# A change to a kernel

A Trainium2 kernel in raw Bass. Each change is traced through the code before it is run; then its result is given, and at the end why.

## The inputs

From the reference program:

~~~python
D_MODEL = 1024
BATCH = 1
SEQ = 1024
DEPTH = 2
GRID_W = 64
CTX_LEN = 256
ROPE_THETA = 10000.0
Q_BLOCK = 128
EPS = 1e-6
HALF_WIDTH = D_MODEL // 2
A_HEAD_DIM = 64
A_HEADS = HALF_WIDTH // A_HEAD_DIM
A_KV_HEADS = 2
A_WIDTH = A_HEADS * A_HEAD_DIM
A_KV_WIDTH = A_KV_HEADS * A_HEAD_DIM
B_HEAD_DIM = 128
B_HEADS = HALF_WIDTH // B_HEAD_DIM
B_WIDTH = B_HEADS * B_HEAD_DIM
B_CONV = 3
B_CHUNK = 128
IN_EVEN = A_WIDTH + 2 * A_KV_WIDTH + 4 * B_WIDTH + 4 * B_HEADS
MIX_EVEN = A_WIDTH + B_WIDTH
C_HEAD_DIM = 64
C_V_DIM = 2 * C_HEAD_DIM
C_HEADS = HALF_WIDTH // C_V_DIM
C_WIDTH = C_HEADS * C_V_DIM
D_HEADS = 4
D_Q_LORA = 256
D_KV_LORA = 128
D_NOPE = 64
D_ROPE = 32
D_V_DIM = HALF_WIDTH // D_HEADS
D_WIDTH = D_HEADS * D_V_DIM
IN_ODD = 3 * C_WIDTH + D_Q_LORA + D_KV_LORA + D_ROPE
MIX_ODD = C_WIDTH + D_WIDTH
N_EXPERTS = 32
N_GROUPS = 4
TOP_K = 2
D_EXPERT = 512
MOE_BLOCK = 128
kernel_name = "hybrid_gqa_mlstm_diffattn_mla_moe_prefix_dit"
~~~

The reference program's inputs, by name, type and shape:

~~~text
x: float32 [1, 1024, 1024]
c: float32 [1, 1024]
ctx: float32 [1, 256, 1024]
c_ctx: float32 [1024]
w_ada: float32 [2, 1024, 6144]
b_ada: float32 [2, 6144]
g_mix: float32 [2, 1024]
g_ffn: float32 [2, 1024]
e_w_in: float32 [1, 1024, 2832]
e_w_out: float32 [1, 1024, 1024]
e_g_q: float32 [1, 64]
e_g_k: float32 [1, 64]
e_conv_w: float32 [1, 3, 1024]
e_conv_b: float32 [1, 1024]
e_b_gates: float32 [1, 16]
e_g_h: float32 [1, 512]
o_w_in: float32 [1, 1024, 1952]
o_w_out: float32 [1, 1024, 1024]
o_g_qc: float32 [1, 64]
o_g_kc: float32 [1, 64]
o_lam: float32 [1, 4, 64]
o_g_sub: float32 [1, 128]
o_g_cq: float32 [1, 256]
o_w_uq: float32 [1, 256, 384]
o_g_ckv: float32 [1, 128]
o_w_ukv: float32 [1, 128, 768]
o_g_qd: float32 [1, 96]
o_g_kd: float32 [1, 96]
w_router: float32 [1024, 32]
b_router: float32 [32]
w1: float32 [2, 32, 1024, 512]
w3: float32 [2, 32, 1024, 512]
w2: float32 [2, 32, 512, 1024]
~~~

## The kernel

This version passes the check below. Parts that the changes do not touch are left out, as marked.

~~~python
import math
from contextlib import ExitStack
import numpy as np
import concourse.bass as bass
from concourse import mybir
F32 = mybir.dt.float32
I32 = mybir.dt.int32
U32 = mybir.dt.uint32
F32R = mybir.dt.float32r
ALU = mybir.AluOpType
ACT = mybir.ActivationFunctionType
AX = mybir.AxisListType
P = 128
D = 1024
KD = D // P
# ... lines 16 to 90 left out
        mm = pe.matmul(ps[:, (at + m) * 2:(at + m) * 2 + 2], row[:, m * P:(m + 1) * P], L.pick[:, :], start=True, stop=True)
# ... lines 92 to 104 left out
def modulation(nc, g, A, L):
    with nc.cleanup_on_exit():
# ... lines 107 to 123 left out
        with nc.Block() as block:
# ... lines 125 to 144 left out
            def _(pe):
                pe.wait_ge(const_in, 16)
                pe.wait_ge(vec_in, 16 * 7)
                pe.transpose(ps_cols[:, 0:COLS_A], rows_a[:, :], g.ident[0:COLS_A, 0:COLS_A])
                pe.transpose(ps_cols[:, 128:128 + COLS_B], rows_b[:, :], g.ident[0:COLS_B, 0:COLS_B]).then_inc(turned, 1)
# ... lines 150 to 163 left out
            def _(act):
                act.wait_ge(c.sem, 3)
                act.activation(th[:, :], g.cols[:, 0:2 * KD], ACT.Tanh, scale=0.5).then_inc(tanh_done, 1)
                for q in range(EARLY):
# ... lines 168 to 170 left out
                    act.copy(mrow[:, q % 2, :], ps_mod[:, q % 2, :]).then_inc(row_out, 1)
# ... lines 172 to 176 left out
            def _(dve):
# ... lines 178 to 181 left out
                dve.tensor_tensor(L.pick[:, :], g.ident[:, 0:2], g.ident[:, 32:34], ALU.add).then_inc(*c.up())
                dve.wait_ge(*c.now())
                dve.tensor_tensor(L.pick[:, :], L.pick[:, :], g.ident[:, 64:66], ALU.add).then_inc(*c.up())
                dve.wait_ge(*c.now())
                dve.tensor_tensor(L.pick[:, :], L.pick[:, :], g.ident[:, 96:98], ALU.add).then_inc(picked, 1)
# ... lines 187 to 245 left out
def even_project(nc, g, A, L):
    QK = AW + AKW
    Z0, V0 = W_Z, W_V
    with nc.cleanup_on_exit():
        w, x = L.w, L.x
        hT = nc.alloc_sbuf_tensor("hT", [P, 2, KD, P], F32)
        S = Shared()
        qk = nc.alloc_sbuf_tensor("qk", [P, QK], F32)
        S.sq = nc.alloc_sbuf_tensor("sq", [P, QK], F32)
        S.nrm = nc.alloc_sbuf_tensor("nrm", [P, QK], F32)
        qkr = S.sq
        S.ra = nc.alloc_sbuf_tensor("ra", [P, AH + AKV, AD // 2], F32)
        S.rb = nc.alloc_sbuf_tensor("rb", [P, AH + AKV, AD // 2], F32)
        vo = nc.alloc_sbuf_tensor("vo", [P, 2 * BW], F32)
        S.ss = nc.alloc_sbuf_tensor("hn_ss", [P, 16], F32)
        S.r = nc.alloc_sbuf_tensor("hn_r", [P, 16], F32)
        S.s1 = nc.alloc_sbuf_tensor("hn_s1", [P, 16], F32)
        S.s2 = nc.alloc_sbuf_tensor("hn_s2", [P, 16], F32)
# ... lines 264 to 278 left out
        with nc.Block() as block:
# ... lines 280 to 296 left out
            def _(pe):
                pe.sem_inc(qt_done, 1)
                def transposes(i, h):
# ... lines 300 to 303 left out
                    for half in range(2):
                        for k in range(4 * half, 4 * half + 4):
                            mm = pe.transpose(ps_ab[:, h, half, (k % 4) * P:(k % 4) * P + P], x[:, h, k * P:(k + 1) * P], g.ident)
                        mm.then_inc(t_done, 1)
                def rows(i, h, groups):
                    pe.wait_ge(h_act, i * 2 + h + 1)
                    pe.wait_ge(h_dve, i * 2 + h + 1)
                    for n in groups:
# ... lines 312 to 318 left out
                        for k in range(KD):
                            mm = pe.matmul(ps_r[:, n, 0:cols[1] - cols[0]], hT[:, h, k, :], w[:, k, cols[0]:cols[1]],
                                           start=k == 0, stop=k == KD - 1)
                        mm.then_inc(r_done, 1)
                def channels(i, h):
                    if place_of(i, h)[0]:
                        pe.wait_ge(L.w_in[2], 16)
                    for half in range(2):
                        for cc in range(4 * half, 4 * half + 4):
                            for k in range(KD):
                                mm = pe.matmul(ps_ab[:, h, half, (cc % 4) * P:(cc % 4) * P + P], w[:, k, Z0 + cc * P:Z0 + (cc + 1) * P],
                                               hT[:, h, k, :], start=k == 0, stop=k == KD - 1)
                        mm.then_inc(z_done, 1)
                def turn_qk(i, h):
# ... lines 333 to 337 left out
                    for j in range(4):
                        pe.transpose(ps_ab[:, h, 0, j * P:(j + 1) * P], qkr[:, j * P:(j + 1) * P], g.ident)
                    pe.transpose(ps_ab[:, h, 1, 0:P], qkr[:, AW:AW + P], g.ident).then_inc(qt_done, 1)
# ... lines 341 to 354 left out
            def _(act):
                act.sem_inc(r_act, 3)
# ... lines 357 to 363 left out
                def modulate(i, h):
                    act.wait_ge(t_done, i * 4 + 2 * h + 1)
                    for k in range(4):
                        gain, shift = modulation_of(g, 0, i, h, k)
                        m = act.activation(hT[:, h, k, :], ps_ab[:, h, 0, k * P:(k + 1) * P], ACT.Identity, scale=gain, bias=shift)
                    m.then_inc(h_act, 1)
                def rows_out(i, h):
                    act.wait_ge(r_done, i * 8 + 4 * h + 1)
                    act.wait_ge(qk_ready, i * 2 + h + 1)
                    act.copy(qk[:, 0:AW].rearrange("p (h k d) -> p k h d", k=AKV, d=AD),
                             ps_r[:, 0, :].rearrange("p (k h d) -> p k h d", k=AKV, d=AD)).then_inc(r_act, 1)
                def v_out(i, h):
                    act.wait_ge(r_done, i * 8 + 4 * h + 3)
                    act.wait_ge(vo_out, i * 32 + 16 * h + 16)
                    act.copy(vo[:, 0:BW], ps_r[:, 2, :]).then_inc(r_act, 1)
# ... lines 379 to 383 left out
                def channels_out(i, h):
                    act.wait_ge(z_done, i * 4 + 2 * h + 1)
                    act.copy(L.zT[:, 0:4, bass.ds(i * 256 + h * P, P)],
                             ps_ab[:, h, 0, :].rearrange("p (a n) -> p a n", n=P)).then_inc(z_act, 1)
                def q_out(i, h):
                    act.wait_ge(qt_done, i * 2 + h + 2)
                    act.copy(L.qT[:, :, bass.ds(i * 256 + h * P, P)],
                             ps_ab[:, h, 0, :].rearrange("p (a n) -> p a n", n=P)).then_inc(qt_act, 1)
                act.sem_inc(vo_out, 16)
                act.sem_inc(qk_ready, 1)
# ... lines 394 to 405 left out
                act.sem_inc(x_sq, 2)
# ... lines 407 to 411 left out
            def _(dve):
                dve.sem_inc(r_dve, 1)
# ... lines 414 to 419 left out
                def modulate(i, h):
                    dve.wait_ge(t_done, i * 4 + 2 * h + 2)
                    for k in range(4, 8):
                        gain, shift = modulation_of(g, 0, i, h, k)
                        m = dve.tensor_scalar(hT[:, h, k, :], ps_ab[:, h, 1, (k - 4) * P:(k - 3) * P], gain, shift, ALU.mult, ALU.add)
# ... lines 425 to 431 left out
                def norm_rope(i, h):
# ... lines 433 to 441 left out
                    dve.sem_inc(qk_ready, 1)
# ... lines 443 to 460 left out
                dve.sem_inc(xh_ready, 2)
# ... lines 462 to 467 left out
def even_mlstm(nc, g, A, L):
# ... lines 469 to 471 left out
    with nc.cleanup_on_exit():
# ... lines 473 to 528 left out
        with nc.Block() as block:
# ... lines 530 to 558 left out
            def _(pool):
# ... lines 560 to 563 left out
                pool.sem_inc(staged, 20)
# ... lines 565 to 585 left out
            def _(pe):
                pe.sem_inc(c_done, 4)
# ... lines 588 to 601 left out
                pe.transpose(ps_k[:, 1, 0:P], a_col, g.ident).then_inc(gp, 1)
                pe.wait_ge(gd, 2)
                pe.transpose(ps_k[0:1, 0, P:2 * P], m_col[:, 0:1], g.ident).then_inc(gp, 1)
                product(1)
                pe.wait_ge(gd, 3)
                pe.matmul(ps_n[:, 1, 0:1], m_row[0:1, 2, :], g.ident[0:1, 0:1], start=True, stop=True).then_inc(gp, 1)
                turn(0)
                pe.wait_ge(gd, 6)
                pe.transpose(ps_k[:, 1, P:2 * P], mx_row, g.ident).then_inc(gp, 1)
                pe.wait_ge(ga, 2)
                pe.transpose(ps_k[:, 0, 2 * P:3 * P], g_row, g.ident)
                pe.transpose(ps_k[:, 0, 3 * P:4 * P], ai_row, g.ident).then_inc(gp, 1)
                pe.wait_ge(gd, 8)
                pe.matmul(ps_s[:, 0, 0:P], g.ident[:, P - 1:P].to_broadcast([P, P]), ai_col, start=True, stop=True)
                pe.matmul(ps_s[:, 1, 0:P], g.ident[:, 0:1].to_broadcast([P, P]), ai_col, start=True, stop=True).then_inc(gp, 1)
# ... lines 617 to 626 left out
                def keys(u, b):
                    pe.wait_ge(kg_ready, u + 2)
                    for h in range(BH):
                        mm = pe.transpose(ps_k[:, 0, h * P:(h + 1) * P], ks[:, b, h, :], g.ident)
# ... lines 631 to 656 left out
            def _(act):
                act.sem_inc(w_ready, 4)
                act.sem_inc(kg_ready, 2)
                def ada_out(n):
# ... lines 661 to 663 left out
                    act.copy(mrow[:, n % 2, :], ps_c[:, n % 2, :]).then_inc(ada_row, 1)
# ... lines 665 to 699 left out
            def _(dve):
# ... lines 701 to 736 left out
                dve.sem_inc(gd, 1)
# ... lines 738 to 746 left out
                dve.sem_inc(gd, 1)
# ... lines 748 to 757 left out
                dve.sem_inc(tabs_ready, 1)
                def convolve(i, par):
# ... lines 760 to 773 left out
                    dve.sem_inc(conv_out, 1)
# ... lines 775 to 787 left out
                dve.sem_inc(z_ready, 1)
                dve.sem_inc(sw_ready, 2)
                dve.sem_inc(n_done, 2)
                dve.sem_inc(h_out, 2)
                dve.sem_inc(c_out, 4)
# ... lines 793 to 836 left out
def even_attend(nc, g, A, L):
# ... lines 838 to 872 left out
    with nc.cleanup_on_exit():
# ... lines 874 to 881 left out
        ps_t = nc.alloc_psum_tensor("ea_ps_t", [P, 2, 512], F32)
# ... lines 883 to 893 left out
        with nc.Block() as block:
            @block.tensor
            def _(pe):
# ... lines 897 to 906 left out
                def turn(n, i):
# ... lines 908 to 913 left out
                    for m in range(4):
                        kt, kv = 2 * i + m // 2, m % 2
                        mm = pe.transpose(ps_t[:, group % 2, m * P:(m + 1) * P], sx[n % 3][:, kv, kt * P:(kt + 1) * P], g.ident)
                    mm.then_inc(t_done, 1)
                def spread(t):
# ... lines 919 to 921 left out
                    for j in range(NJ):
                        for kv in range(AKV):
                            mm = pe.matmul(ps_t[AD * kv:AD * kv + AD, group % 2, j * P:(j + 1) * P],
                                           inv[:, t % 2, kv * NJ + j:kv * NJ + j + 1].to_broadcast([P, AD]), g.ident, start=True, stop=True)
# ... lines 926 to 957 left out
            def _(act):
# ... lines 959 to 967 left out
                def turn_out(n, i):
# ... lines 969 to 975 left out
                    act.copy(pT[:, t % 2, 2 * i:2 * i + 2, :, j * P:(j + 1) * P],
                             ps_t[:, group % 2, :].rearrange("p (k v q) -> p k v q", k=2, v=AKV)).then_inc(t_act, 1)
                def spread_out(t):
# ... lines 979 to 981 left out
                    act.copy(rb[:, t % 2, :], ps_t[:, r_group[t] % 2, :]).then_inc(t_act, 1)
# ... lines 983 to 993 left out
            def _(dve):
# ... lines 995 to 1011 left out
                def turn_out(n, i):
# ... lines 1013 to 1017 left out
                    dve.tensor_copy(pT[:, t % 2, 2 * i:2 * i + 2, :, j * P:(j + 1) * P],
                                    ps_t[:, group % 2, :].rearrange("p (k v q) -> p k v q", k=2, v=AKV)).then_inc(t_dve, 1)
# ... lines 1020 to 1046 left out
def broadcast_rows(pe, g, ps, col, done):
    for k in range(KD):
        mm = pe.matmul(ps[:, k * P:(k + 1) * P], col[:, k:k + 1].to_broadcast([P, P]), g.ident, start=True, stop=True)
    mm.then_inc(done, 1)
def mix_out(nc, g, A, layer, M, R):
# ... lines 1052 to 1063 left out
    with nc.cleanup_on_exit():
# ... lines 1065 to 1093 left out
        with nc.Block() as block:
# ... lines 1095 to 1144 left out
            def _(pe):
# ... lines 1146 to 1154 left out
                def cat(n):
# ... lines 1156 to 1161 left out
                    for half in range(2 - NH, 2):
                        for k in range(4):
                            mm = pe.transpose(ps_c[:, half, k * P:(k + 1) * P], M.halves[half](tile)[:, k * P:(k + 1) * P], g.ident)
# ... lines 1165 to 1178 left out
                def turn_f(n):
# ... lines 1180 to 1182 left out
                    for half in range(2):
                        for k in range(4 * half, 4 * half + 4):
                            mm = pe.transpose(ps_f[:, half, (k % 4) * P:(k % 4) * P + P], f[:, n % 2, k * P:(k + 1) * P], g.ident)
# ... lines 1186 to 1207 left out
            def _(act):
                for n in range(NROW):
                    act.wait_ge(row_mm, n + 1)
                    act.copy(rows[:, n, :], ps_row[n % 2]).then_inc(row_out, 1)
                def cat_out(n):
                    if n > 1:
                        act.wait_ge(o_done, n - 1)
                    for half in range(2 - NH, 2):
                        act.wait_ge(c_done, NH * n + half + NH - 1)
                        act.copy(cT[:, n % 2, 4 * half:4 * half + 4, :], ps_c[:, half, :].rearrange("p (k t) -> p k t", t=P)).then_inc(c_act, 1)
                def f_out(n):
                    if n:
                        act.wait_ge(r_done, n)
                    for half in range(2):
                        act.wait_ge(f_done, 2 * n + half + 1)
                        act.copy(fT[:, 4 * half:4 * half + 4, :], ps_f[:, half, :].rearrange("p (k t) -> p k t", t=P)).then_inc(f_act, 1)
# ... lines 1224 to 1243 left out
            def _(dve):
# ... lines 1245 to 1247 left out
                for a, b in groups:
# ... lines 1249 to 1258 left out
                    dve.sem_inc(stats, 1)
# ... lines 1260 to 1299 left out
def odd_front(nc, g, A, L, R):
# ... lines 1301 to 1308 left out
    with nc.cleanup_on_exit():
# ... lines 1310 to 1313 left out
        hT = L.scratch[:, 4 * D:6 * D].rearrange("p (b k t) -> p b k t", b=2, t=P)
# ... lines 1315 to 1330 left out
        ps_x = nc.alloc_psum_tensor("of_ps_x", [P, 2, 512], F32)
        bank = {"q": 0, "k": 1, "v": 2, "l": 3}
# ... lines 1333 to 1342 left out
        with nc.Block() as block:
# ... lines 1344 to 1389 left out
            def _(pe):
                for n, (kind, ps) in enumerate(((1, ps_a), (0, ps_x))):
                    broadcast_rows(pe, g, ps[:, :, :].rearrange("p a n -> p (a n)"), g.mod[:, V_G2 * KD:V_G2 * KD + KD, kind], row_mm)
                def turn_x(n):
                    pe.wait_ge(xh_ready, n + 1)
                    if n:
                        pe.wait_ge(h_ready, n)
                        pe.wait_ge(zt_out, n)
                    else:
                        pe.wait_ge(row_out, 2)
                    if n > 1:
                        pe.wait_ge(qt_out, n - 1)
                    for k in range(KD):
                        mm = pe.transpose(ps_a[:, k // 4, (k % 4) * P:(k % 4 + 1) * P], y[:, 0, k * P:(k + 1) * P], g.ident)
                    mm.then_inc(t_done, 1)
                def rows(n, m):
# ... lines 1406 to 1415 left out
                    for k in range(KD):
                        mm = pe.matmul(ps_r[:, bank[m], 0:b - a], hT[:, n % 2, k, :], w[:, k, a:b], start=k == 0, stop=k == KD - 1)
                    mm.then_inc(done[m], 1)
                def turn_qk(n):
                    pe.wait_ge(qkr_ready, n + 1)
                    pe.wait_ge(h_ready, min(n + 2, NT))
                    for half in range(0 if lat(n) else 1, 2):
                        for j in range(4):
                            mm = pe.transpose(ps_a[:, half, j * P:(j + 1) * P], qkr[:, half * CW + j * P:half * CW + (j + 1) * P], g.ident)
                    mm.then_inc(qt_done, 1)
                def turn_lat(n):
# ... lines 1427 to 1430 left out
                    for half in range(0 if lat(n) else 1, 2):
                        for j in range(4):
                            mm = pe.transpose(ps_x[:, half, j * P:(j + 1) * P], qkr2[:, half * DH + j, :], g.ident)
                    mm.then_inc(lt_done, 1)
                def turn_z(n):
# ... lines 1436 to 1438 left out
                    for k in range(0 if lat(n) else 2, 3):
                        mm = pe.transpose(ps_a[:, 0, k * P:(k + 1) * P], zl[:, k * P:(k + 1) * P], g.ident)
                    mm.then_inc(zt_done, 1)
                def up(n):
# ... lines 1443 to 1452 left out
                    for half, ps in enumerate((ps_r[:, bank["k"], 0:KV], ps_x[:, 0, 0:KV])):
                        mm = pe.matmul(ps, zT[:, 2, :], wukv[:, half * KV:(half + 1) * KV], start=True, stop=True)
                    mm.then_inc(u_done, 1)
                turn_x(0)
                for n in range(NT):
# ... lines 1458 to 1467 left out
                    if n + 1 < NT:
                        turn_x(n + 1)
# ... lines 1470 to 1473 left out
            def _(act):
                act.wait_ge(row_mm, 1)
                act.copy(ctx_row, ps_a[:, :, :]).then_inc(row_out, 1)
                act.wait_ge(row_mm, 2)
                act.copy(row, ps_x[:, :, :].rearrange("p a n -> p (a n)")).then_inc(row_out, 1)
# ... lines 1479 to 1484 left out
                def modulate(n):
# ... lines 1486 to 1489 left out
                    for k in range(KD):
                        m = act.activation(hT[:, n % 2, k, :], ps_a[:, k // 4, (k % 4) * P:(k % 4 + 1) * P], ACT.Identity,
                                           scale=g.gain[:, 1, 0, k:k + 1, kind], bias=g.mod[:, 48 + V_SH1 * KD + k:48 + V_SH1 * KD + k + 1, kind])
                    m.then_inc(h_ready, 1)
                def latent_out(n):
# ... lines 1495 to 1499 left out
                    act.copy(zl[:, :], ps_r[:, bank["l"], 0:LZ + DR])
                    act.activation(zj[:, 0:DQL], ps_r[:, bank["l"], 0:DQL], ACT.Square, accum_out=zs[:, 0:1])
                    act.activation(zj[:, DQL:LZ], ps_r[:, bank["l"], DQL:LZ], ACT.Square, accum_out=zs[:, 1:2]).then_inc(out["l"], 1)
                def k_out(n):
# ... lines 1504 to 1506 left out
                    act.copy(qk[:, CW:], ps_r[:, bank["k"], :]).then_inc(out["k"], 1)
                def q_out(n):
                    if lat(n):
                        act.wait_ge(done["q"], lats(n + 1))
                        act.copy(qk[:, 0:CW], ps_r[:, bank["q"], :]).then_inc(out["q"], 1)
# ... lines 1512 to 1517 left out
                def v_out(n):
# ... lines 1519 to 1521 left out
                    act.copy(vst[:, 0:CW], ps_r[:, bank["v"], :]).then_inc(out["v"], 1)
                def turned_qk(n):
                    act.wait_ge(qt_done, n + 1)
                    if lat(n):
                        act.copy(L.qcT[:, :, (n - NTC) * P:(n - NTC + 1) * P], ps_a[:, 0, :].rearrange("p (a n) -> p a n", n=P))
                    act.copy(L.kcT[:, :, n * P:(n + 1) * P], ps_a[:, 1, :].rearrange("p (a n) -> p a n", n=P)).then_inc(qt_out, 1)
                def turned_lat(n):
                    act.wait_ge(lt_done, n + 1)
                    if lat(n):
                        act.copy(L.qdT[:, :, (n - NTC) * P:(n - NTC + 1) * P], ps_x[:, 0, :].rearrange("p (a n) -> p a n", n=P))
                    act.copy(L.kdT[:, :, n * P:(n + 1) * P], ps_x[:, 1, :].rearrange("p (a n) -> p a n", n=P)).then_inc(lt_out, 1)
                def turned_z(n):
# ... lines 1534 to 1537 left out
                    act.copy(zT[:, a:, :], ps_a[:, 0, a * P:3 * P].rearrange("p (k t) -> p k t", t=P)).then_inc(zt_out, 1)
                def up_out(n):
# ... lines 1540 to 1544 left out
                    if lat(n):
                        act.copy(qk2[:, 0:DH, :], ps_r[:, bank["l"], 0:QW].rearrange("p (n d) -> p n d", d=DK))
                    for half, ps in enumerate((ps_r[:, bank["k"], 0:KV], ps_x[:, 0, 0:KV])):
                        kv = ps.rearrange("p (n d) -> p n d", d=DN + DV)
                        act.copy(qk2[:, DH + 2 * half:DH + 2 * half + 2, 0:DN], kv[:, :, 0:DN])
                        act.copy(vst[:, CW + half * 2 * DV:CW + (half + 1) * 2 * DV].rearrange("p (n d) -> p n d", d=DV), kv[:, :, DN:])
                    act.copy(qk2[:, DH:, DN:DK], zl[:, LZ:].unsqueeze(1).to_broadcast([P, DH, DR])).then_inc(u_out, 1)
# ... lines 1552 to 1586 left out
            def _(dve):
# ... lines 1588 to 1644 left out
                def heads_out(n):
# ... lines 1646 to 1659 left out
                    dve.sem_inc(qkr_ready, 1)
                def latent_heads_out(n):
# ... lines 1662 to 1675 left out
                    dve.sem_inc(lr_ready, 1)
# ... lines 1677 to 1699 left out
def odd_attend(nc, g, A, L):
# ... lines 1701 to 1716 left out
    with nc.cleanup_on_exit():
# ... lines 1718 to 1723 left out
        ps_t = nc.alloc_psum_tensor("oa_ps_t", [P, 2, 512], F32)
# ... lines 1725 to 1729 left out
        with nc.Block() as block:
# ... lines 1731 to 1736 left out
            def _(pe):
# ... lines 1738 to 1749 left out
                def turn(J, gi):
# ... lines 1751 to 1759 left out
                    for at, kt in enumerate(GROUPS[gi]):
                        mm = pe.transpose(ps_t[:, group % 2, at * P:(at + 1) * P], sx[:, n % 3, m, kt * P:(kt + 1) * P], g.ident)
# ... lines 1762 to 1793 left out
            def _(act):
# ... lines 1795 to 1798 left out
                def turn_out(J, gi):
# ... lines 1800 to 1803 left out
                    act.copy(pT[:, J % 3, kts[0] * P:(kts[-1] + 1) * P], ps_t[:, (NG_ * J + gi) % 2, 0:len(kts) * P]).then_inc(t_out, 1)
# ... lines 1805 to 1879 left out
def route(nc, g, A, layer, R, nt, block):
# ... lines 1881 to 1897 left out
    half, base = sb("half", NE), sb("base", NE)
# ... lines 1899 to 1903 left out
    ps_a = R.ps_u[:, 0, :]
    ps_b = R.ps_u[:, 1, :]
    ps_c = R.ps_y[:, 0, :]
    ps_d = R.ps_y[:, 1, :]
    ps_l = R.ps_l[:, :]
    c = Count(nc, tag + "dve_step")
    R.tabled, R.listed, R.ada_done = s("tabled"), s("listed"), s("ada_done")
# ... lines 1911 to 1914 left out
    ps_mod = (R.ps_g[:, :], R.ps_x[:, :])
# ... lines 1916 to 1931 left out
    def _(act):
        for n in range(len(chunks)):
# ... lines 1934 to 1936 left out
            act.copy(mrow[:, n % 2, :], ps_mod[n % 2]).then_inc(ada_row, 1)
# ... lines 1938 to 1949 left out
    def _(pe):
# ... lines 1951 to 1955 left out
        def turn(n):
            pe.wait_ge(ada_row, n + 1)
            ada_turn(pe, g, R.ps_t[:, :], 4 * n, mrow[:, n % 2, :], ada_turned)
# ... lines 1959 to 1965 left out
        pe.matmul(ps_d[:, 0:NE], spread2[0:NE, :], g.ident[0:NE, 0:NE], start=True, stop=True).then_inc(base_in, 1)
# ... lines 1967 to 1971 left out
        for a in range(2 * nt):
            if a % PIECE == 0:
                pe.wait_ge(low_in, a // PIECE + 1)
            mm = pe.matmul(ps_l[:, 0:LISTW], low[:, a * P:(a + 1) * P], high[:, a * LISTW:(a + 1) * LISTW], start=a == 0, stop=a == 2 * nt - 1)
# ... lines 1976 to 1980 left out
    def _(dve):
# ... lines 1982 to 2022 left out
        dve.tensor_tensor(diag[0:NE, :], code[0:NE, :], g.ident[0:NE, 0:NE], ALU.mult).then_inc(*c.up())
# ... lines 2024 to 2052 left out
        dve.sem_inc(ranked, 1)
# ... lines 2054 to 2093 left out
        dve.sem_inc(R.tabled, 1)
        for t in range(1, nt):
            own()
            dve.tensor_tensor(sel[:, t * NE:(t + 1) * NE], sel[:, (t - 1) * NE:t * NE], ps_b[:, (t - 1) * NE:t * NE], ALU.add).then_inc(*c.up())
        own()
        dve.tensor_tensor(key[:, 0:n], key[:, 0:n], sel[:, 0:n], ALU.add).then_inc(*c.up())
        dve.wait_ge(base_in, 1)
        own()
        dve.scalar_tensor_tensor(out=te(key), in0=ps_d[:, 0:NE].unsqueeze(1).to_broadcast([P, nt, NE]), scalar=2048.0, in1=te(key),
                                 op0=ALU.mult, op1=ALU.add).then_inc(*c.up())
        pl = place[:, :].rearrange("p (t k) -> p t k", k=2)
        for k, one in enumerate((one1, one2)):
            own()
            dve.tensor_tensor(te(one), te(one), te(key), ALU.mult).then_inc(*c.up())
            own()
            dve.tensor_reduce(pl[:, :, k], te(one), AX.X, ALU.add).then_inc(*c.up())
        own()
        dve.tensor_copy(place_i[:, :], place[:, :]).then_inc(*c.up())
        own()
        dve.tensor_scalar(lo[:, :], place_i[:, :], 2047, None, ALU.bitwise_and).then_inc(*c.up())
        dve.tensor_scalar(hi[:, :], place_i[:, :], 11, None, ALU.logical_shift_right).then_inc(*c.up())
        own()
        dve.tensor_copy(rank_f[:, :], lo[:, :]).then_inc(*c.up())
        dve.tensor_scalar(lo[:, :], lo[:, :], 6, None, ALU.logical_shift_right).then_inc(*c.up())
        dve.tensor_copy(hi_f[:, :], hi[:, :]).then_inc(*c.up())
        own()
        dve.tensor_copy(sixty_f[:, :], lo[:, :]).then_inc(*c.up())
        dve.tensor_tensor(rank_f[:, :], rank_f[:, :], hi_f[:, :], ALU.add).then_inc(*c.up())
        own()
        dve.scalar_tensor_tensor(out=R.dest[:, 0:2 * nt], in0=sixty_f[:, :], scalar=float(HALF), in1=rank_f[:, :], op0=ALU.mult, op1=ALU.add).then_inc(*c.up())
        own()
        dve.tensor_scalar(lo[:, :], R.dest[:, 0:2 * nt], P - 1, None, ALU.bitwise_and).then_inc(*c.up())
        dve.tensor_scalar(hi[:, :], R.dest[:, 0:2 * nt], 7, None, ALU.logical_shift_right).then_inc(*c.up())
        own()
        dve.tensor_copy(lo_f[:, :], lo[:, :]).then_inc(*c.up())
        dve.tensor_copy(hi_f[:, :], hi[:, :]).then_inc(*c.up())
        own()
        h3 = high[:, :].rearrange("p (a b) -> p a b", b=LISTW)
        dve.tensor_tensor(h3, row_no[:, 0:LISTW].unsqueeze(1).to_broadcast([P, 2 * nt, LISTW]), hi_f[:, :].unsqueeze(2).to_broadcast([P, 2 * nt, LISTW]), ALU.is_equal).then_inc(*c.up())
        own()
        h4 = high[:, :].rearrange("p (t b) -> p t b", b=2 * LISTW)
        dve.tensor_tensor(h4, h4, tok[:, :].unsqueeze(2).to_broadcast([P, nt, 2 * LISTW]), ALU.mult).then_inc(*c.up())
        own()
        for a in range(0, 2 * nt, PIECE):
            w = min(PIECE, 2 * nt - a)
            dve.tensor_tensor(low[:, a * P:(a + w) * P].rearrange("p (a b) -> p a b", b=P), row_no[:, :].unsqueeze(1).to_broadcast([P, w, P]),
                              lo_f[:, a:a + w].unsqueeze(2).to_broadcast([P, w, P]), ALU.is_equal).then_inc(low_in, 1)
        dve.tensor_tensor(gs[:, 2 * nt:3 * nt], gs[:, 0:nt], gs[:, nt:2 * nt], ALU.add).then_inc(*c.up())
        own()
        dve.reciprocal(gs[:, 3 * nt:4 * nt], gs[:, 2 * nt:3 * nt]).then_inc(*c.up())
        own()
        for k in range(2):
            dve.tensor_tensor(R.gate[:, 0:nt, k], gs[:, k * nt:(k + 1) * nt], gs[:, 3 * nt:4 * nt], ALU.mult).then_inc(*c.up())
        dve.wait_ge(list_mm, 1)
        dve.tensor_copy(R.list[:, :], ps_l[:, 0:LISTW]).then_inc(R.listed, 1)
        at = slice(4 * chunks[0], 4 * chunks[-1] + 4)
        dve.wait_ge(ada_turned, len(chunks))
        dve.tensor_tensor(g.mod[:, at, :], R.ps_t[:, 0:8 * len(chunks)].rearrange("p (a w) -> p a w", w=2),
                          g.ba[:, at].unsqueeze(2).to_broadcast([P, 4 * len(chunks), 2]), ALU.add).then_inc(R.ada_done, 1)
        if layer == 0:
            dve.wait_ge(R.ada_done, 1)
            ada_gain(dve, g, 1, 1).then_inc(*c.up())
            own()
def experts_of(sp, R, pair):
    return [sp.value_load(R.perm[0:1, bass.ds(pair * 2 + h, 1)], min_val=0, max_val=NE - 1) for h in range(2)]
def load_chunk(sp, A, layer, R, e, u, c):
    slot = (u * PER_PAIR + c) % RING
    for h in range(2):
        if c < 8:
            name, k2 = ("w1", "w3")[c // 4], c % 4
            src = A[name][layer, bass.ds(e[h], 1), k2 * 256:(k2 + 1) * 256, :].rearrange("o (k p) n -> p (o k) n", p=P)
            dst = R.w[:, slot, h, :].rearrange("p (k n) -> p k n", n=DE)
        else:
            src = A["w2"][layer, bass.ds(e[h], 1), (c - 8) * P:(c - 7) * P, :].rearrange("o p n -> p (o n)")
            dst = R.w[:, slot, h, :]
        sp.dma_start(dst, src).then_inc(R.w_in[slot], 16)
def experts(nc, g, A, layer, M, R, block):
    tag = f"ex{layer}_"
    def s(name):
        return nc.alloc_semaphore(tag + name)
    idx = nc.alloc_sbuf_tensor(tag + "idx", [P, 1], I32)
# ... lines 2175 to 2181 stand in the diff
        s("gate_done"), s("up_done"), s("th_done"), s("th_used"), s("h_ready"), s("h_turned"), s("hT_ready"))
    y_done, y_act, y_dve, y_st = s("y_done"), s("y_act"), s("y_dve"), s("y_st")
    def total_rounds(eng):
        return eng.value_load(R.table[0:1, NPAIR:NPAIR + 1], min_val=NPAIR, max_val=MAXB)
    @block.sync
    def _(sp):
        def last_round(pair):
            entry = sp.value_load(R.table[0:1, pair:pair + 1], min_val=0, max_val=32 * 64 - 1)
            last = entry // 32 + entry % 32 + pair
            return nc.s_assert_within(last, 0, MAXB - 1, skip_runtime_bounds_check_because="MAXB rounds at most")
        for pair in range(1, NPAIR):
            e = experts_of(sp, R, pair)
            for c in range(PER_PAIR):
                q = pair * PER_PAIR + c
                if q < RING:
                    continue
                of, chunk = (q - RING) // PER_PAIR, (q - RING) % PER_PAIR
                if c == 0 or chunk == 0:
                    last = last_round(of)
                sp.wait_ge(w_used, last * PER_PAIR + (chunk + 2))
                load_chunk(sp, A, layer, R, e, pair, c)
        if layer:
            sp.wait_ge(w_used, last * PER_PAIR + (R.x_chunks[-1] + 2))
            for n in range(NTL):
                sp.dma_start(R.x_left[:, n, :], M.x_rows(n)).then_inc(R.x_in, 16)
    @block.gpsimd
    def _(pool):
        def gather(gb):
            pool.tensor_copy(idx[:, 0:1], R.list[:, bass.ds(gb, 1)]).then_inc(idx_done, 1)
            pool.wait_ge(idx_done, gb + 1)
            pool.sem_inc(idx_seen, 1)
            pool.indirect_dma_start(out=xg[:, :], out_offset=None, in_=R.f_dram,
                                    in_offset=bass.IndirectOffsetOnAxis(idx[:, 0:1].bitcast(U32), 0)).then_inc(gathered, 16)
        pool.wait_ge(R.listed, 1)
        gather(0)
        total = total_rounds(pool)
        with pool.Fori(0, total) as gb:
            pool.wait_ge(x_turned, gb * 2 + 2)
            gather(nc.s_assert_within(gb + 1, 1, MAXB, skip_runtime_bounds_check_because="a round more than there are, which nothing reads"))
        pool.wait_ge(gathered, total * 16 + 16)
# ... lines 2222 to 2243 stand in the diff
                q = pair * PER_PAIR + c
                pe.wait_ge(R.w_in[q % RING], (q // RING + 1) * 32)
            def weight(c):
                return R.w[:, (pair * PER_PAIR + c) % RING, :, :]
            def used(mm):
                mm.then_inc(w_used, 1)
            pe.wait_ge(x_act, gb + 1)
            for k in range(KD):
# ... lines 2252 to 2258 stand in the diff
                                   start=k == 0, stop=k == KD - 1)
                    if k % 2 == 0 and h == 0:
                        used(mm)
            mm.then_inc(gate_done, 1)
            for f in range(2):
                for k in range(KD):
                    if k % 2 == 0 and f == 0:
                        take(4 + k // 2)
                    for h in range(2):
                        rows = slice(h * HALF, (h + 1) * HALF)
                        at = (k % 2) * DE + f * 256
                        mm = pe.matmul(ps_u[rows, f, 0:256], xT[:, k, rows], weight(4 + k // 2)[:, h, at:at + 256],
# ... lines 2271 to 2280 stand in the diff
                take(8 + k)
                if k == 0:
                    pe.wait_ge(hT_ready, gb * 2 + 1)
                if k == 2:
                    pe.wait_ge(hT_ready, gb * 2 + 2)
                for half in range(2):
                    for h in range(2):
                        rows = slice(h * HALF, (h + 1) * HALF)
                        mm = pe.matmul(ps_y[rows, half, :], hT[:, k, rows], weight(8 + k)[:, h, half * 512:(half + 1) * 512],
                                       start=k == 0, stop=k == 3)
                        if half == 0 and h == 0:
# ... lines 2292 to 2303 stand in the diff
            entry = pe.value_load(R.table[0:1, pair:pair + 1], min_val=0, max_val=32 * 64 - 1)
            start = nc.s_assert_within(entry // 32, 0, MAXB - NPAIR, skip_runtime_bounds_check_because="MAXB rounds at most, one each for the pairs") + pair
            rounds = nc.s_assert_within(entry % 32 + 1, 1, 32, skip_runtime_bounds_check_because="each pair has a round")
            with pe.Fori(0, rounds) as b:
                round_of(pair, nc.s_assert_within(start + b, 0, MAXB - 1, skip_runtime_bounds_check_because="MAXB rounds at most"))
    @block.scalar
    def _(act):
        act.sem_inc(th_used, 1)
# ... lines 2312 to 2318 stand in the diff
        with act.Fori(0, total) as gb:
            act.wait_ge(gate_done, gb + 1)
            act.wait_ge(th_used, gb + 1)
            act.activation(th[:, :], ps_g[:, :], ACT.Tanh, scale=0.5).then_inc(th_done, 1)
            copy_x(gb + 1)
            act.wait_ge(y_done, gb * 2 + 1)
            act.wait_ge(y_st, gb * 16 + 16)
            act.copy(y[:, 0:512], ps_y[:, 0, :]).then_inc(y_act, 1)
            act.wait_ge(y_act, gb + 2)
            act.wait_ge(y_dve, gb + 2)
            act.dma_start(R.y_dram[bass.ds(gb * P, P), :], y[:, :]).then_inc(y_st, 16)
        act.wait_ge(y_st, total * 16 + 16)
        act.sem_inc(written, 1)
    @block.vector
# ... lines 2333 to 2339 stand in the diff
            dve.wait_ge(th_done, gb + 1)
            dve.scalar_tensor_tensor(out=hr[:, :], in0=th[:, :], scalar=1.0, in1=ps_g[:, :], op0=ALU.add, op1=ALU.mult).then_inc(th_used, 1)
            dve.wait_ge(th_used, gb + 2)
            for f in range(2):
# ... lines 2344 to 2351 stand in the diff
            dve.tensor_copy(y[:, 512:1024], ps_y[:, 1, :]).then_inc(y_dve, 1)
def combine(nc, g, A, M, R):
    def s(name):
        return nc.alloc_semaphore("cb_" + name)
    x = R.x_left
    y = R.w[:, 0:NTL, :, :]
    row = R.w[:, NTL, 0, :]
    ps = R.ps_u[:, :, :].rearrange("p a n -> p (a n)")
    row_mm, row_out, y_scaled, x_new, x_st = s("row_mm"), s("row_out"), s("y_scaled"), s("x_new"), s("x_st")
    y_in = [s(f"y_in{n}") for n in range(NTL)]
    c = Count(nc, "cb_dve_step")
    with nc.Block() as block:
        @block.sync
        def _(sp):
            for n in range(NTL):
                sp.wait_ge(x_new, n + 1)
                sp.dma_start(R.final(n), x[:, n, :]).then_inc(x_st, 16)
            sp.wait_ge(x_st, 16 * NTL)
        @block.gpsimd
        def _(pool):
            for n in range(NTL):
                for k in range(2):
                    pool.indirect_dma_start(out=y[:, n, k, :], out_offset=None, in_=R.y_dram,
                                            in_offset=bass.IndirectOffsetOnAxis(R.dest[:, 2 * n + k:2 * n + k + 1].bitcast(U32), 0)).then_inc(y_in[n], 16)
            for n in range(NTL):
                pool.wait_ge(y_in[n], 32)
        @block.tensor
        def _(pe):
            broadcast_rows(pe, g, ps, g.mod[:, 48 + V_G2 * KD:48 + V_G2 * KD + KD, 0], row_mm)
        @block.scalar
        def _(act):
            act.wait_ge(row_mm, 1)
            act.copy(row, ps).then_inc(row_out, 1)
            for n in range(NTL):
                act.wait_ge(y_in[n], 32)
                act.activation(y[:, n, 0, :], y[:, n, 0, :], ACT.Copy, scale=R.gate[:, n, 0:1]).then_inc(y_scaled, 1)
        @block.vector
        def _(dve):
            def own():
                dve.wait_ge(*c.now())
            dve.wait_ge(row_out, 1)
            dve.wait_ge(R.x_in, 16 * NTL)
            for n in range(NTL):
                y0, y1 = y[:, n, 0, :], y[:, n, 1, :]
                dve.wait_ge(y_scaled, n + 1)
                dve.scalar_tensor_tensor(out=y0, in0=y1, scalar=R.gate[:, n, 1:2], in1=y0, op0=ALU.mult, op1=ALU.add).then_inc(*c.up())
                own()
                dve.tensor_tensor(y0, y0, row, ALU.mult).then_inc(*c.up())
                own()
                dve.tensor_tensor(x[:, n, :], x[:, n, :], y0, ALU.add).then_inc(x_new, 1)
def ffn(nc, g, A, layer, M, R, nt, upto):
    with nc.cleanup_on_exit():
        with nc.cleanup_on_exit():
            R.list = nc.alloc_sbuf_tensor(f"list{layer}", [P, LISTW], I32)
            R.table = nc.alloc_sbuf_tensor(f"table{layer}", [P, NPAIR + 1], I32)
            R.perm = nc.alloc_sbuf_tensor(f"perm{layer}", [P, NE], I32)
            R.w = nc.alloc_sbuf_tensor(f"w_ring{layer}", [P, RING, 2, 1024], F32)
            R.work = nc.alloc_sbuf_tensor(f"work{layer}", [P, WORK], F32)
            R.w_in = [nc.alloc_semaphore(f"w_in{q}_{layer}") for q in range(RING)]
            done = NPAIR * PER_PAIR - RING
            R.x_chunks = [q - (NPAIR - 2) * PER_PAIR for q in range(done, done + NTL // 2)]
            at = done % RING
            R.x_left = R.w[:, at:at + NTL // 2, :, :].rearrange("p a h d -> p (a h) d")
            R.x_in = nc.alloc_semaphore(f"x_left_in{layer}")
            R.ps_u = nc.alloc_psum_tensor(f"ps_u{layer}", [P, 2, 512], F32)
            R.ps_y = nc.alloc_psum_tensor(f"ps_y{layer}", [P, 2, 512], F32)
            R.ps_l = nc.alloc_psum_tensor(f"ps_l{layer}", [P, 512], F32)
            R.ps_g, R.ps_x, R.ps_t = (nc.alloc_psum_tensor(f"{n}{layer}", [P, 512], F32) for n in ("ps_g", "ps_x", "ps_t"))
            with nc.Block() as block:
                route(nc, g, A, layer, R, nt, block)
                experts(nc, g, A, layer, M, R, block)
            if upto in (5, 6):
                return
            if layer:
                combine(nc, g, A, M, R)
def build(nc, A, out, upto=99, only=None):
    g = Shared()
    g.x_dram = nc.dram_tensor("x_stream", (T, D), F32, kind="Internal").ap()
    g.consts = nc.alloc_sbuf_tensor("consts_sb", [P, NCONST], F32)
    g.ident = g.consts[:, 0:P]
# ... lines 2432 to 2443 left out
    R = Shared()
    R.f_dram = nc.dram_tensor("f_dram", (T, D), F32, kind="Internal").ap()
    g.y_dram = R.y_dram = nc.dram_tensor("y_dram", (P * MAXB, D), F32, kind="Internal").ap()
    R.dest = nc.alloc_sbuf_tensor("dest", [P, 2 * NT], I32)
    R.gate = nc.alloc_sbuf_tensor("gate", [P, NT, 2], F32)
    g.v_dram = nc.dram_tensor("v_dram", (T, CW + DH * DV), F32, kind="Internal").ap()
    R.scores = nc.alloc_sbuf_tensor("scores", [P, NT, NE], F32)
# ... lines 2451 to 2470 left out
        if only is None or 2 in only:
# ... lines 2472 to 2511 left out
    R.final = lambda t: out[0, t * P:(t + 1) * P, :]
# ... lines 2513 to 2557 left out
~~~

## The check

Each version is built for the chip and then run in the instruction-level simulator with its race detector on. The run must end, and the outputs must be finite and agree with the reference within bounds. A version can fail by a data race, a semaphore race, a deadlock, NaN or inf, wrong values, a read of memory that it has not written, or a refusal by the build. The simulator fills memory that was never written with NaN and refuses most reads of bytes that still belong to an earlier tile. The race detector takes semaphore waits and drains, with what follows from them, as order. Queue order serves between TensorE's matmuls and transposes, except in the row-tile case below; on another engine it does not order a compute instruction's write after an earlier compute instruction's read, whatever the distance. It also counts as data races, when nothing orders them, two engines on one PSUM bank and 32-partition quadrant, reads included; two matmuls from different row tiles of one tiling mode into one bank and quadrant; and two Pool instructions in which different Q7 cores both read or both write the same 16 partitions, the cores being counted from each operand's start partition. A wait on an engine's compute instruction covers its earlier compute instructions. Most reads of SBUF or PSUM bytes last written under another tensor's name are refused, padding included.

## Change 1, to the kernel above

~~~diff
--- before.py
+++ after.py
@@ -2175,7 +2175,9 @@
     xg, th, hr, y = R.work[:, 0:D], R.work[:, 2 * D:2 * D + DE], R.work[:, 2 * D + DE:3 * D], R.work[:, 3 * D + DE:4 * D + DE]
     xT = R.work[:, D:2 * D].rearrange("p (k t) -> p k t", t=P)
     hT = R.work[:, 3 * D:3 * D + DE].rearrange("p (k t) -> p k t", t=P)
-    ps_g, ps_u, ps_x, ps_t, ps_y = R.ps_g, R.ps_u, R.ps_x, R.ps_t, R.ps_y
+    ps_g, ps_u, ps_t, ps_y = R.ps_g, R.ps_u, R.ps_t, R.ps_y
+    ps_x = (R.ps_x[:, :], R.ps_l[:, :])
+    ps_h = (ps_t[:, 0:256], ps_g[:, 0:256])
     w_used, written = s("w_used"), s("written")
     idx_done, idx_seen, gathered, x_turned, x_act, x_dve = s("idx_done"), s("idx_seen"), s("gathered"), s("x_turned"), s("x_act"), s("x_dve")
     gate_done, up_done, th_done, th_used, h_ready, h_turned, hT_ready = (
@@ -2222,22 +2224,18 @@
         pool.sem_inc(idx_seen, 1)
     @block.tensor
     def _(pe):
-        pe.sem_inc(x_dve, 1)
         pe.sem_inc(y_act, 1)
         pe.sem_inc(y_dve, 1)
-        def turn_x(gb, half):
-            if half == 0:
-                pe.wait_ge(gathered, gb * 16 + 16)
-                pe.wait_ge(x_dve, gb + 1)
-            else:
-                pe.wait_ge(x_act, gb + 1)
-            for k in range(4):
-                mm = pe.transpose(ps_x[:, k * P:(k + 1) * P], xg[:, (4 * half + k) * P:(4 * half + k + 1) * P], g.ident)
-            mm.then_inc(x_turned, 1)
+        def turn_x(gb):
+            pe.wait_ge(gathered, gb * 16 + 16)
+            for half in range(2):
+                for k in range(4):
+                    mm = pe.transpose(ps_x[half][:, k * P:(k + 1) * P], xg[:, (4 * half + k) * P:(4 * half + k + 1) * P], g.ident)
+                mm.then_inc(x_turned, 1)
         def turn_h(gb, f):
             pe.wait_ge(h_ready, gb * 2 + f + 1)
-            for k in range(2 * f, 2 * f + 2):
-                mm = pe.transpose(ps_t[:, k * P:(k + 1) * P], hr[:, k * P:(k + 1) * P], g.ident)
+            for k in range(2):
+                mm = pe.transpose(ps_h[f][:, k * P:(k + 1) * P], hr[:, (2 * f + k) * P:(2 * f + k + 1) * P], g.ident)
             mm.then_inc(h_turned, 1)
         def round_of(pair, gb):
             def take(c):
@@ -2252,7 +2250,7 @@
                 if k % 2 == 0:
                     take(k // 2)
                 if k == 4:
-                    pe.wait_ge(x_dve, gb + 2)
+                    pe.wait_ge(x_dve, gb + 1)
                 for h in range(2):
                     rows = slice(h * HALF, (h + 1) * HALF)
                     mm = pe.matmul(ps_g[rows, :], xT[:, k, rows], weight(k // 2)[:, h, (k % 2) * DE:(k % 2 + 1) * DE],
@@ -2271,10 +2269,10 @@
                                        start=k == 0, stop=k == KD - 1)
                         if h == 0 and (f == 0 and k == 0 or f == 1 and k % 2 == 0 and k):
                             used(mm)
-                    if f == 1 and k == 3:
-                        turn_h(gb, 0)
                 mm.then_inc(up_done, 1)
-            turn_x(gb + 1, 0)
+            turn_h(gb, 0)
+            turn_x(gb + 1)
+            turn_h(gb, 1)
             pe.wait_ge(y_act, gb + 1)
             pe.wait_ge(y_dve, gb + 1)
             for k in range(4):
@@ -2292,12 +2290,8 @@
                             used(mm)
                     if k == 3:
                         mm.then_inc(y_done, 1)
-                if k == 0:
-                    turn_h(gb, 1)
-                if k == 1:
-                    turn_x(gb + 1, 1)
-        turn_x(0, 0)
-        turn_x(0, 1)
+        pe.wait_ge(R.listed, 1)
+        turn_x(0)
         pe.wait_ge(R.ada_done, 1)
         pe.wait_ge(R.tabled, 1)
         for pair in range(NPAIR):
@@ -2312,7 +2306,7 @@
         act.sem_inc(y_st, 16)
         def copy_x(gb):
             act.wait_ge(x_turned, gb * 2 + 1)
-            act.copy(xT[:, 0:4, :], ps_x[:, :].rearrange("p (k t) -> p k t", t=P)).then_inc(x_act, 1)
+            act.copy(xT[:, 0:4, :], ps_x[0].rearrange("p (k t) -> p k t", t=P)).then_inc(x_act, 1)
         copy_x(0)
         act.wait_ge(R.tabled, 1)
         total = total_rounds(act)
@@ -2333,7 +2327,7 @@
     def _(dve):
         def copy_x(gb):
             dve.wait_ge(x_turned, gb * 2 + 2)
-            dve.tensor_copy(xT[:, 4:8, :], ps_x[:, :].rearrange("p (k t) -> p k t", t=P)).then_inc(x_dve, 1)
+            dve.tensor_copy(xT[:, 4:8, :], ps_x[1].rearrange("p (k t) -> p k t", t=P)).then_inc(x_dve, 1)
         copy_x(0)
         total = total_rounds(dve)
         with dve.Fori(0, total) as gb:
@@ -2344,8 +2338,9 @@
                 cols = slice(f * 256, (f + 1) * 256)
                 dve.wait_ge(up_done, gb * 2 + f + 1)
                 dve.scalar_tensor_tensor(out=hr[:, cols], in0=hr[:, cols], scalar=0.5, in1=ps_u[:, f, 0:256], op0=ALU.mult, op1=ALU.mult).then_inc(h_ready, 1)
+            for f in range(2):
                 dve.wait_ge(h_turned, gb * 2 + f + 1)
-                dve.tensor_copy(hT[:, 2 * f:2 * f + 2, :], ps_t[:, f * 256:(f + 1) * 256].rearrange("p (k t) -> p k t", t=P)).then_inc(hT_ready, 1)
+                dve.tensor_copy(hT[:, 2 * f:2 * f + 2, :], ps_h[f].rearrange("p (k t) -> p k t", t=P)).then_inc(hT_ready, 1)
             copy_x(gb + 1)
             dve.wait_ge(y_done, gb * 2 + 2)
             dve.wait_ge(y_st, gb * 16 + 16)
~~~

### Trace

1. The hunks, in order.
   - Aliases: `ps_x` becomes the pair (`R.ps_x`, `R.ps_l`). `ps_h` is the pair (`ps_t[:, 0:256]`, `ps_g[:, 0:256]`).
   - PE head: the seed `pe.sem_inc(x_dve, 1)` goes. `turn_x(gb)` does both halves after `gathered` alone. `turn_h` writes `ps_h[f]`.
   - Gate loop: the k == 4 wait becomes `x_dve >= gb + 1`.
   - After the up product: `turn_h(gb, 0)`, `turn_x(gb + 1)`, `turn_h(gb, 1)`.
   - Down loop: the interleaved `turn_h` and `turn_x` are gone. The prologue waits `R.listed`, then calls `turn_x(0)`.
   - ACT and DVE `copy_x` read `ps_x[0]` and `ps_x[1]`.
   - DVE: both `h_ready` operations come first, then both `hT` copies, from `ps_h[f]`.

2. Shapes and legality. `ps_x[half][:, k * P:(k + 1) * P]` with k = 0..3 covers 512 fp32, one bank. `ps_h[f]` has 256 columns and k = 0, 1 fills 0:256, which rearranges to [P, 2, P], matching `hT[:, 2 * f:2 * f + 2, :]`. The source `hr[:, (2 * f + k) * P: ...]` covers 0:256 for f = 0 and 256:512 for f = 1, as before. No allocation is added; the PSUM tensors still total 2+2+1+3 = 8 banks. The readers are ACT and DVE, which the Trainium skill's PSUM page allows. All operands are fp32.

3. Does `turn_x(0)` overwrite `ps_l` while routing still needs it? Route's list matmuls write `ps_l[:, 0:LISTW]`, and DVE reads them with `dve.tensor_copy(R.list[:, :], ps_l[:, 0:LISTW]).then_inc(R.listed, 1)`. The PE waits `R.listed >= 1` before `turn_x(0)`. That DVE copy precedes its `ada_turned` wait, and its `list_mm` comes from earlier PE work, so there is no cycle. `gathered` also follows from Pool's wait on `R.listed`. Closed.

4. Is `R.ps_x` free at `turn_x(0)`? It is one of `ps_mod`, read by ACT in `act.copy(mrow[:, n % 2, :], ps_mod[n % 2]).then_inc(ada_row, 1)`. The PE's `turn(n)` waits `ada_row, n + 1`. The calls of `turn` are in left-out lines, but DVE waits `ada_turned >= len(chunks)`. The old `turn_x(0, 0)` wrote this same bank at this same program point with only `gathered` and a pre-seeded `x_dve` before it, so the change does not alter this access.

5. `x_dve` counts. Seed 0 now. DVE `copy_x(0)` gives 1, and `copy_x(gb + 1)` in round gb gives gb + 2. Round gb reads `xT[:, 4:8]`, filled by `copy_x(gb)`, when the count is gb + 1. Round 0 waits 1, round 5 waits 6, round total−1 waits total. The old wait of gb + 2 counted the PE seed of 1. The counts agree, and every increment now comes from DVE. `x_act` runs likewise: 1 after `copy_x(0)`, and round gb waits gb + 1.

6. WAR on the x banks. In round gb `turn_x(gb + 1)` overwrites both. ACT's read of `ps_x[0]` in `copy_x(gb)` raised `x_act` to gb + 1, waited at round start. DVE's read of `ps_x[1]` raised `x_dve` to gb + 1, waited at k == 4. Both waits stand earlier in the PE program. While ACT reads bank `R.ps_x`, the PE may fill `R.ps_l`: different banks, no collision.

7. WAR on `xT`. ACT writes `xT[:, 0:4]` after `x_turned >= 2(gb+1)+1`, DVE `xT[:, 4:8]` after 2(gb+1)+2. Those increments are on transposes issued after every gate and up matmul of round gb. The Trainium skill's TensorE page says matmuls complete in program order, so all readers of the old `xT` are finished. Closed.

8. `xg`. Pool in iteration gb waits `x_turned >= 2gb + 2`, then gathers gb + 1. The count 2gb + 2 is on the last transpose of `turn_x(gb)`, so all eight reads are done. `turn_x(gb + 1)` waits `gathered >= 16(gb+1) + 16`: 32 in round 0, 16·total + 16 in the last. Pool's last iteration supplies gather number total. Only one gather is in flight at a time, so its increments cannot be confused with another's.

9. Does `turn_h(gb, 1)` in `ps_g` hit a live reader? Readers of the gate are ACT's tanh (`th_done`) and DVE's `scalar_tensor_tensor` (`th_used`). DVE waits `th_done >= gb + 1` before its read and `th_used >= gb + 2` before either `h_ready` operation. The PE waits `h_ready >= 2gb + 2`. Round 0 needs th_done 1, th_used 2 (seed included), h_ready 2. Both gate reads precede the transposes.

10. Does the next gate product overwrite `ps_g` before `hT` is copied? DVE reads `ps_h[1]` and raises `hT_ready` to 2gb + 2. The down loop at k == 2 holds `pe.wait_ge(hT_ready, gb * 2 + 2)`, before round gb + 1 starts. Its k == 0 matmuls have `start=True` for each row half, clearing the bits on their own quadrants, so the transposed data is not accumulated. ACT's next tanh waits `gate_done`, so it cannot meet DVE's read of `ps_h[1]` in that bank.

11. `ps_t` with `ada_turn`. DVE reads `R.ps_t` and raises `R.ada_done`, and the PE waits this before the pair loop. Afterwards `turn_h(gb, 0)` follows the previous round's `hT_ready >= 2(gb−1)+2`, so the old `ps_h[0]` read is over. The final `g.mod` write keeps its order.

12. `hr` and `hT`. DVE rewrites `hr` in round gb + 1 only after its waits `h_turned >= 2gb + 1` and `2gb + 2`, on PE instructions that themselves waited `h_ready`; the same-engine accesses are ordered through them. DVE writes `hT` after `h_turned >= 2gb + 1`, whose transposes are issued after round gb−1's down matmuls, so those reads are complete. The f = 0 and f = 1 copies touch disjoint columns.

13. Cycle hunt in round gb. PE completes gate and up. DVE needs `th_done` (ACT, from `gate_done`) and `up_done` 2gb+1, 2gb+2, then gives both `h_ready`. PE does `turn_h(gb, 0)`; `turn_x(gb + 1)` needs only the gather, released by `x_turned` 2gb + 2; `turn_h(gb, 1)` follows. DVE then gets both `h_turned`, gives `hT_ready`, and runs `copy_x(gb + 1)`. ACT's `copy_x(gb + 1)` needs `x_turned` 2gb + 3, already issued ahead of the down product. PE waits `y_act` and `y_dve` at gb + 1, given in round gb−1 or by seeds. DVE's new order waits on nothing that PE withholds until a later DVE step. Trip 0 and trip total−1 behave alike.

14. `up_done` banks: `ps_u[rows, f, 0:256]` puts f = 1 in a bank apart from the one DVE reads at f = 0. Round gb + 1's up writes come after `h_ready` 2gb + 2. Unchanged and still held by `turn_h`.

15. Weight ring. The `used(mm)` sites remain 4 gate + 4 up + 4 down. Removing transposes from between them changes no count, and `w_used` still rides on matmuls completing in order. The moved transposes carry none of these increments.

16. Weighing. No fault was found. The riskiest new access is the transpose of the second `hr` half into the gate's bank `ps_g`; it is closed before by `pe.wait_ge(h_ready, gb * 2 + f + 1)` behind DVE's `th_used` wait, and after by `pe.wait_ge(hT_ready, gb * 2 + 2)`. The reuse of `ps_l` closes on `pe.wait_ge(R.listed, 1)`. The forecast is that the version passes.

Verdict before the run: it passes the check (chance of passing: 95 in 100).

### Result

The version passed the check. It also gave the right result on a Trainium2 chip.

## Why change 1 passed

A near version failed with a data race:

~~~text
PsumBankConflict: PSUM bank conflict (core 0): PE WRITE(ps_t0) and the earlier DVE READ(ps_t0) both use PSUM bank 7, partitions 0-31, and nothing orders them: the earlier instruction is DVE instruction #1592 and engine PE is only synchronized with DVE instructions through #1591.
Prior Instruction I-13191 : DVE TensorCopy wait:S[ex0_h_turned]>=R[DVE_tmp_13182] out=[dt.float32@work0_set+3072:[[4704, 128], [1, 256]]] in=[dt.float32@ps_t0_set:[[512, 128], [1, 256]]]  update:S[ex0_hT_ready]++1
[cut]
~~~

From that version to this one:

~~~diff
--- before.py
+++ after.py
@@ -2178,4 +2178,5 @@
     ps_g, ps_u, ps_t, ps_y = R.ps_g, R.ps_u, R.ps_t, R.ps_y
     ps_x = (R.ps_x[:, :], R.ps_l[:, :])
+    ps_h = (ps_t[:, 0:256], ps_g[:, 0:256])
     w_used, written = s("w_used"), s("written")
     idx_done, idx_seen, gathered, x_turned, x_act, x_dve = s("idx_done"), s("idx_seen"), s("gathered"), s("x_turned"), s("x_act"), s("x_dve")
@@ -2234,6 +2235,6 @@
         def turn_h(gb, f):
             pe.wait_ge(h_ready, gb * 2 + f + 1)
-            for k in range(2 * f, 2 * f + 2):
-                mm = pe.transpose(ps_t[:, k * P:(k + 1) * P], hr[:, k * P:(k + 1) * P], g.ident)
+            for k in range(2):
+                mm = pe.transpose(ps_h[f][:, k * P:(k + 1) * P], hr[:, (2 * f + k) * P:(2 * f + k + 1) * P], g.ident)
             mm.then_inc(h_turned, 1)
         def round_of(pair, gb):
@@ -2340,5 +2341,5 @@
             for f in range(2):
                 dve.wait_ge(h_turned, gb * 2 + f + 1)
-                dve.tensor_copy(hT[:, 2 * f:2 * f + 2, :], ps_t[:, f * 256:(f + 1) * 256].rearrange("p (k t) -> p k t", t=P)).then_inc(hT_ready, 1)
+                dve.tensor_copy(hT[:, 2 * f:2 * f + 2, :], ps_h[f].rearrange("p (k t) -> p k t", t=P)).then_inc(hT_ready, 1)
             copy_x(gb + 1)
             dve.wait_ge(y_done, gb * 2 + 2)
~~~

In the new DVE order both `h_ready` increments come before either `hT` copy. The PE's wait for `turn_h(gb, 1)`, `h_ready` at 2gb + 2, therefore no longer covers DVE's read of the first turned half. This version puts the halves in two banks, `ps_h = (ps_t[:, 0:256], ps_g[:, 0:256])`, so the second transpose cannot meet that read.

The near version kept both halves in `ps_t`. Its message names DVE #1592, a TensorCopy of 256 columns from the start of `ps_t0` into `work0_set+3072`, the first half of `hT`. The PE was synchronized only through #1591, likely the second `h_ready` operation. The PE write is likely `turn_h(gb, 1)`. Disjoint columns do not help: the deciding rule, in the message and the PSUM page of the Trainium skill, goes by bank and 32-partition quadrant.

In the kernel before the change, the first `hT` copy stood ahead of the second `h_ready` operation on DVE, so the same wait covered it.

The borrowed `ps_g` is safe. DVE waits `th_done` and `th_used` before either `h_ready` operation, and `pe.wait_ge(hT_ready, gb * 2 + 2)` precedes the next gate product. The next write to `ps_t` follows that wait too.

The trace in hindsight. The forecast was right. Steps 9 and 10 decided it: they close the reuse of `ps_g` from both sides. Step 11 closes `ps_t` across rounds. One question was never put: whether `turn_h(gb, 1)` could meet DVE's read of `ps_h[0]` in the same round, which is the near version's race. The bank split listed in step 1 answers it, but no step says so. Step 4 rests on left-out calls of `turn`; its `ada_turned` wait stands after `R.listed` on DVE and so does not itself order `turn_x(0)`. The pass settles that doubt for the checker.

To carry over. When consumer copies are moved behind all the increments that a producer waits on, check whether each wait still covers the earlier PSUM read. If it does not, add a wait, or confirm that the next write goes to a different bank or 32-partition quadrant, since disjoint columns of one bank and quadrant still collide.
